# A change to a kernel

A Trainium2 kernel in raw Bass. Each change is traced through the code before it is run; then its result is given, and at the end why.

## The inputs

From the reference program:

~~~python
D_MODEL = 1024
BATCH = 1
SEQ = 512
DEPTH = 1
DEC_BATCH = 1
DEC_SEQ = 32
PAST_LEN = 128
CHUNK = 64
CONV_WIDTH = 31
D_CONV = D_MODEL
D_GMLP = D_MODEL
GMLP_CHUNK = 128
GMLP_GROUPS = 8
GMLP_GROUP_DIM = D_GMLP // GMLP_GROUPS
N_GROUPS = 4
EXPERTS_PER_GROUP = 8
N_EXPERTS = N_GROUPS * EXPERTS_PER_GROUP
TOP_K = 2
D_EXPERT = D_MODEL // 4
D_IN = 2 * D_CONV + 2 * D_GMLP + 2 * D_MODEL
EPS = 1e-6
kernel_name = "hybrid_conv_gmlp_hmoe_stream_step"
_drawn_inputs = setup_inputs
def setup_inputs(seed: int = 0) -> dict:
    key = jax.random.key(seed)
    ks = jax.random.split(key, 40)
    f32 = jnp.float32
    nrm = lambda k, shape, s: jax.random.normal(k, shape, f32) * s
    L = DEPTH
    return {
        "x_prompt": nrm(ks[0], (BATCH, SEQ, D_MODEL), 1.0),
        "x_sample": nrm(ks[1], (DEC_BATCH, DEC_SEQ, D_MODEL), 1.0),
        "cache_conv": nrm(ks[2], (L, DEC_BATCH, CONV_WIDTH - 1, D_CONV), 1.0),
        "c_prompt": nrm(ks[3], (BATCH, D_MODEL), 1.0),
        "c_sample": nrm(ks[4], (DEC_BATCH, D_MODEL), 1.0),
        "w_ada": nrm(ks[5], (L, D_MODEL, 6 * D_MODEL), 0.5 * D_MODEL ** -0.5),
        "b_ada": nrm(ks[6], (L, 6 * D_MODEL), 0.02),
        "g_norm1": 1.0 + nrm(ks[7], (L, D_MODEL), 0.02),
        "g_norm2": 1.0 + nrm(ks[8], (L, D_MODEL), 0.02),
        "w_in": nrm(ks[9], (L, D_MODEL, D_IN), D_MODEL ** -0.5),
        "b_in": nrm(ks[10], (L, D_IN), 0.02),
        "conv_w": nrm(ks[11], (L, CONV_WIDTH, D_CONV), CONV_WIDTH ** -0.5),
        "conv_b": nrm(ks[12], (L, D_CONV), 0.02),
        "ln_g": 1.0 + nrm(ks[13], (L, D_CONV), 0.02),
        "ln_b": nrm(ks[14], (L, D_CONV), 0.02),
        "w_a": nrm(ks[15], (L, D_CONV, D_MODEL), D_CONV ** -0.5),
        "v_ln_g": 1.0 + nrm(ks[16], (L, D_GMLP), 0.02),
        "v_ln_b": nrm(ks[17], (L, D_GMLP), 0.02),
        "w_s": nrm(ks[18], (L, GMLP_GROUPS, GMLP_CHUNK, GMLP_CHUNK), GMLP_CHUNK ** -0.5),
        "b_s": 1.0 + nrm(ks[19], (L, GMLP_GROUPS, GMLP_CHUNK), 0.1),
        "w_b": nrm(ks[20], (L, D_GMLP, D_MODEL), D_GMLP ** -0.5),
        "w_o": nrm(ks[21], (L, D_MODEL, D_MODEL), D_MODEL ** -0.5),
        "w_rg": nrm(ks[22], (L, D_MODEL, N_GROUPS), D_MODEL ** -0.5),
        "b_rg": nrm(ks[23], (L, N_GROUPS), 0.01),
        "w_re": nrm(ks[24], (L, D_MODEL, N_EXPERTS), D_MODEL ** -0.5),
        "b_re": nrm(ks[25], (L, N_EXPERTS), 0.01),
        "w_gate": nrm(ks[26], (L, N_EXPERTS, D_MODEL, D_EXPERT), D_MODEL ** -0.5),
        "w_up": nrm(ks[27], (L, N_EXPERTS, D_MODEL, D_EXPERT), D_MODEL ** -0.5),
        "w_down": nrm(ks[28], (L, N_EXPERTS, D_EXPERT, D_MODEL), D_EXPERT ** -0.5),
        "g_final": 1.0 + nrm(ks[29], (D_MODEL,), 0.02),
        "w_ada_f": nrm(ks[30], (D_MODEL, 2 * D_MODEL), 0.5 * D_MODEL ** -0.5),
        "b_ada_f": nrm(ks[31], (2 * D_MODEL,), 0.02),
    }
def setup_inputs(seed=0):
    import zlib
    import numpy as np
    out = dict(_drawn_inputs(seed))
    spreads = {}
    factors = {'g_norm2': 5.136,
     'b_in': 2.748,
     'conv_b': 8.0,
     'ln_g': 8.0,
     'ln_b': 8.0,
     'v_ln_g': 2.842,
     'v_ln_b': 2.873,
     'b_s': 4.05,
     'b_rg': 8.0,
     'b_re': 8.0,
     'g_final': 8.306,
     'b_ada_f': 2.812}
    for name, (base, spread) in spreads.items():
        noise = np.random.default_rng([zlib.crc32(name.encode()), seed]).standard_normal(out[name].shape)
        drawn = base * np.exp(spread * noise) if base else spread * noise
        out[name] = __import__('jax').numpy.asarray(drawn.astype(out[name].dtype))
    for name, factor in factors.items():
        out[name] = (out[name] * factor).astype(out[name].dtype)
    return out
~~~

## The kernel

This version passes the check below. Parts that the changes do not touch are left out, as marked.

~~~python
from contextlib import ExitStack
import numpy as np
import concourse.bass as bass
from concourse import mybir
F32 = mybir.dt.float32
F32R = mybir.dt.float32r
I32 = mybir.dt.int32
BF16 = mybir.dt.bfloat16
U32 = mybir.dt.uint32
ALU = mybir.AluOpType
ACT = mybir.ActivationFunctionType
AX = mybir.AxisListType.X
# ... lines 13 to 28 left out
NG, EPG, NE = 4, 8, 32
# ... lines 30 to 33 left out
NSTATIC, NWIDE = 4, 5
NDYN = NE - NSTATIC
NPAIR = (NDYN - NWIDE + 1) // 2
OWN = NSTATIC // 2 + NWIDE + NPAIR
# ... lines 38 to 41 left out
NLOG = NG + NE
# ... lines 43 to 49 left out
def build(nc, a, y_out, hist_p_out, hist_s_out, v_out):
    with ExitStack() as ctx:
# ... lines 52 to 56 left out
        def split_parts(name, at, *dims):
# ... lines 58 to 60 left out
            with ExitStack() as place:
                if at:
                    place.enter_context(nc.sbuf_tensor(f"{name}_before", [P, at], F32))
# ... lines 64 to 71 left out
        def halves_of(at, n):
            with ExitStack() as place:
                place.enter_context(nc.sbuf_tensor("b3_before", [P, at], F32))
                return place.enter_context(nc.sbuf_tensor("b3", [P, n], BF16))[:, :]
        b3 = halves_of(O_X + KT * T, D)
        arena = sb("arena", [P, ARENA])
# ... lines 78 to 99 left out
        before = view(O_U + 2560, P)
# ... lines 101 to 202 left out
        dve_step = sem("dve_step")
# ... lines 204 to 214 left out
        x1_ready, x1_sd, h2_ready, h2_ps, h2_copied = (sem(n) for n in ("x1_ready", "x1_sd", "h2_ready", "h2_ps", "h2_copied"))
        h2_stored = [sem("h2_stored0"), sem("h2_stored1")]
        log_ps, log_ready, e_ready, oh_ready, rank_ps, tab_ready, tab_ps = (sem(n) for n in ("log_ps", "log_ready", "e_ready", "oh_ready", "rank_ps", "tab_ready", "tab_ps"))
        routed = sem("routed")
        tokens_known = sem("tokens_known")
        own_tab, own_ps, owned = sem("own_tab"), sem("own_ps"), sem("owned")
        gu_full = [sem(f"gu_full{r}") for r in range(4)]
        wd_full = [sem(f"wd_full{r}") for r in range(4)]
        g_idx, s_idx = sem("g_idx"), sem("s_idx")
        gathered = [sem("gathered0"), sem("gathered1")]
        scattered = [sem("scattered0"), sem("scattered1")]
        t_ps, hg_ready, gu_done, sil_ready, he_ready, he_ps, het_ready, down_done = (sem(n) for n in ("t_ps", "hg_ready", "gu_done", "sil_ready", "he_ready", "he_ps", "het_ready", "down_done"))
        experts_done, weighed, f_sample = sem("experts_done"), sem("weighed"), sem("f_sample")
        g2_in, g2_scaled, g2_ready, y_dve = sem("g2_in"), sem("g2_scaled"), sem("g2_ready"), sem("y_dve")
        fin_in, pair_in = sem("fin_in"), [sem(f"pair_in{t}") for t in range(TT)]
        f_sum, f_sd, f_out, f_stored = (sem(n) for n in ("f_sum", "f_sd", "f_out", "f_stored"))
        OHs = sb("OHs", [P, TT, NE], BF16)
        iotaI = sb("iotaI", [P, SLOTS], I32)
        iota = sb("iota", [P, SLOTS])
        tokidI = sb("tokidI", [P, TT], I32)
        tokid = sb("tokid", [P, TT])
        valid = sb("valid", [P, TT])
        steps = sb("steps", [P, STEPS])
        lg = table(TT, NLOG)
        one_g = table(TT, NG)
        one_e = table(2, TT, EPG)
        lsel = table(2, TT, EPG)
        prod = table(2 * TT, NE)
        scr = table(TT, EPG)
        mx = table(4, TT)
        diffs = table(TT, NG + 1)
        exps = table(TT, NG + 1)
        vals = table(3, 2, TT)
        OH = table(2, TT, NE)
        rank = table(2, TT)
        cmp = table(NE, STEPS)
        cum = table(2, 2 * NE)
        outside = table(2, TT)
        ovs = table(2, TT)
        eid = table(2, TT)
        q8 = table(2 * TT, STEPS)
        rev = table(1, EPG)
        q = table(2, TT)
        tile = table(2, TT)
        off = table(2, TT)
        TOH = table(2 * TT, UNITS)
        FOH = table(2 * TT, CAP)
        R = table(2 * TT, 2 * 3 * TILES)
        un = table(TILES)
        key = table(1, NDYN)
        higher = table(NDYN, NDYN)
        place = table(8, NDYN)
        base = table(3, NE)
        owned_by = table(2, NE)
        revn = table(1, NE)
        own_col = table(2)
        is_wide = table(2, TT)
        assert at_w[0] <= ARENA
        NCONST = 14 + STEPS
        block = ctx.enter_context(nc.Block())
        def cnt(i, c, per=1, more=0):
            return c * per + more if i is None else i * per + (c * per + more)
        def col(i, c):
            return slice(c, c + 1) if i is None else ds(i + c, 1)
        def slot(t):
            return (t + 1) % 2
        def tiles(eng, first, last, step, peeled=0):
            peeled += (last + 1 - first - peeled) % 2
            for t in range(first, first + peeled):
                step(None, t, slot(t))
            first += peeled
            if first <= last:
                with eng.Fori(0, (last + 1 - first) // 2) as half:
                    i = half * 2
                    for m in range(2):
                        step(i, first + m, slot(first + m))
        def some_overflow(eng):
            eng.wait_ge(owned, 1)
            n = eng.value_load(owner[0:1, UNITS:UNITS + 1], min_val=0, max_val=OVER)
            return eng.If(n > 2 * (ALWAYS - OWN))
# ... lines 295 to 301 stand in the diff
        LOADS = len(last_use)
        def unit_of(n):
            t = min(t for t, ns in enumerate(in_tile) if n in ns)
            return 2 * (t - 1) + in_tile[t].index(n)
        def uses(n):
            return n // 4 + 1
        def later(t):
            return 2 if t % 2 == 1 else 0, -3 if t % 2 == 1 else -2
        def full(eng, n):
            eng.wait_ge(w_full[n % 2], 32 * (n // 2 - 1))
        U_A, U_V, U_U, U_G, U_YB, U_YA, U_O = 4, 12, 14, 18, 26, 30, 34
        Q_A, Q_U = 4, 12
        NGATE = 2 * KT
        NB, EARLY = 12, 3
        V_ORDER = [(0, 0), (1, 0), None, (2, 0), (3, 0), (0, 1), (1, 1), (2, 1), (3, 1)]
        V_BANK = [0, 1, 2, 4, 5, 0, 1, 2, 3]
        w_ada = a["w_ada"][0].rearrange("(k p) n -> p k n", p=P)
        w_adaf = a["w_ada_f"].rearrange("(k p) n -> p k n", p=P)
        w_in = a["w_in"][0].rearrange("(k p) n -> p k n", p=P)
        w_a = a["w_a"][0].rearrange("(k p) n -> p k n", p=P)
        w_b = a["w_b"][0].rearrange("(k p) n -> p k n", p=P)
        w_o = a["w_o"][0].rearrange("(k p) n -> p k n", p=P)
        w_gate = a["w_gate"][0].rearrange("e (p k) n -> e p (k n)", p=P)
        w_up = a["w_up"][0].rearrange("e (p k) n -> e p (k n)", p=P)
        w_down = a["w_down"][0].rearrange("e (k p) n -> e p k n", p=P)
        b_adaf = a["b_ada_f"].rearrange("(o n) -> o n", o=1)
        @block.sync
        def _(sp):
            for t in range(4):
                sp.dma_start(x[:, t, :], a["x_prompt"][0, t * P:(t + 1) * P, :]).then_inc(x_in[t], 16)
            sp.dma_start(x[0:NSAMPLE, 4, :], a["x_sample"][0]).then_inc(x_in[4], 16)
            for n in range(4):
                sp.dma_start(W1[n], w_ada[:, :, n * BLK:(n + 1) * BLK]).then_inc(ada1_in[n], 16)
            def half_load(n, src, col0):
                sp.wait_ge(w_used, n - 1)
                for m in range(2):
                    sp.dma_start(W[n % 2][:, 4 * m:4 * m + 4, :], src[:, 4 * m:4 * m + 4, col0:col0 + BLK]).then_inc(w_full[n % 2], 16)
            def unit_load(n, cols, src=w_in):
                sp.wait_ge(w_used, n - 1 if n >= U_A + 2 else n - 3)
                for m in range(2):
                    sp.dma_start(WP[n % 2][:, m], src[:, :, cols[m]:cols[m] + P]).then_inc(w_full[n % 2], 16)
            for n in range(KT):
                unit_load(U_A + n, (n * P, D + n * P))
            for n in range(2):
                half_load(U_V + n, w_in, 3 * D + n * BLK)
            for n in range(4):
                unit_load(U_U + n, [2 * D + (2 * n + m) * P for m in range(2)])
            for n in range(8):
                c0 = 5 * D if n < 4 else 4 * D
                unit_load(U_G + n, [c0 + (2 * (n % 4) + m) * P for m in range(2)])
            def branch_load(q):
                unit_load(U_YB + q, [(2 * (q % 4) + m) * P for m in range(2)], w_b if q < 4 else w_a)
            def mod_of(m):
                return (w_ada, a["b_ada"], (4 + m) * BLK) if m < 8 else (w_adaf, b_adaf, (m - 8) * BLK)
            def load_mod(m):
                src, bias, c0 = mod_of(m)
                sp.dma_start(AW[m % 2], src[:, :, c0:c0 + BLK]).then_inc(mod_in[m % 2], 16)
            def load_bias(m):
                src, bias, c0 = mod_of(m)
                sp.dma_start(brow[:, m % 2, :], bias[:, c0:c0 + BLK].to_broadcast([2, BLK])).then_inc(bias_in[m % 2], 16)
            def mod_vec(n, rows, s):
                return mod[s:s + 1, n * D:(n + 1) * D].to_broadcast([rows, D])
            branch_load(0)
            branch_load(1)
            sp.wait_ge(gated, KT)
            load_mod(0)
            sp.wait_ge(w_used, U_YB)
            load_mod(1)
            load_bias(0)
            load_bias(1)
            for j in range(NGATE):
                if j % 2 == 1 and j // 2 + 2 < 8:
                    branch_load(j // 2 + 2)
                if 3 <= j < 3 + NB - 2:
                    sp.wait_ge(mod_ps, j - 2)
                    load_mod(j - 1)
                if 4 <= j < 4 + NB:
                    m = j - 4
                    sp.wait_ge(mod_added, m + 1)
                    sp.dma_start(mod[:, (4 + m) * BLK:(5 + m) * BLK], mrow[:, m % 2, :]).then_inc(mod_stored[m % 2], 16)
# ... lines 382 to 417 left out
            def load_owned(at, r):
                at = slice(at, at + 1) if isinstance(at, int) else ds(at, 1)
                e = sp.value_load(owner[0:1, at], min_val=0, max_val=NE - 1)
# ... lines 421 to 453 left out
        def _(pe):
# ... lines 455 to 684 left out
            for t in range(TT):
                for s in range(t + 1):
                    pe.matmul(PS[:, 1, t * NE:(t + 1) * NE], beforeB[:, :] if s == t else onesB[:, :], OHs[:, s, :],
                              start=(s == 0), stop=(s == t))
            for s in range(TT):
                last = pe.matmul(PS[:, 1, TT * NE:(TT + 1) * NE], onesB[:, :], OHs[:, s, :], start=(s == 0), stop=(s == TT - 1))
# ... lines 691 to 782 left out
        def _(act):
# ... lines 784 to 830 left out
            act.dma_start(brb[:, NG:NLOG], a["b_re"].to_broadcast([P, NE])).then_inc(rt_in, 16)
# ... lines 832 to 962 left out
            def load_d(at, r):
                at = slice(at, at + 1) if isinstance(at, int) else ds(at, 1)
                e = act.value_load(owner[0:1, at], min_val=0, max_val=NE - 1)
# ... lines 966 to 1002 left out
        def _(dve):
            steps_done = [0]
            def then(ins):
                steps_done[0] += 1
                ins.then_inc(dve_step, 1)
                dve.wait_ge(dve_step, steps_done[0])
            def soon(ins):
                steps_done[0] += 1
                ins.then_inc(dve_step, 1)
# ... lines 1012 to 1021 left out
            soon(dve.tensor_reduce(pick[:, :], ident[:, :].rearrange("p (q c) -> p c q", c=NSAMPLE)[:, 0:2, :], AX, ALU.add))
# ... lines 1023 to 1053 left out
            for s in range(2):
                ins = dve.scalar_tensor_tensor(out=S1[:, s, :], in0=VT[:, COL_MOD + 2 * KT + s:COL_MOD + 4 * KT:2], scalar=1.0,
# ... lines 1056 to 1068 left out
            for r in range(3):
                dve.tensor_copy(b3[32 * r:32 * r + 1, :], rest).then_inc(bias_split, 1)
                if r < 2:
                    dve.wait_ge(bias_split, r + 1)
                    then(dve.tensor_copy(piece, b3[32 * r:32 * r + 1, :]))
                    then(dve.tensor_tensor(rest, rest, piece, ALU.subtract))
            def tile_of(buf, j, c0, n):
                return buf[:, ds(j, 1), c0:c0 + n].rearrange("p o t -> p (o t)")
            def low_u(n):
                for m in range(2):
                    dve.wait_ge(gw_high, 2 * n + m + 1)
                    dve.tensor_tensor(wL2[n % 2][:, m], WP[n % 2][:, m], wH2[n % 2][:, m], ALU.subtract).then_inc(u_split, 1)
            for i in range(0, KT, 2):
# ... lines 1082 to 1099 left out
                if i == 2:
                    dve.wait_ge(g_high, KT)
                    for j in range(KT):
                        dve.tensor_tensor(gL[:, j, :], hT[:, j, :], gH[:, j, :], ALU.subtract).then_inc(g_split, 1)
                if i == 4:
                    low_u(0)
            def add_tiles(src):
                dve.wait_ge(dve_step, steps_done[0])
                for j in range(1, KT):
                    ins = dve.tensor_tensor(rstdc[:, :], src[:, 0, :] if j == 1 else rstdc[:, :], src[:, j, :], ALU.add)
# ... lines 1110 to 1126 left out
            for t in (3, 4, 0, 1, 2):
                w = WIDTH[t]
                vt = v[0:w, t, :]
                ins = dve.tensor_scalar(vt, vt, mv[0:w, t, 0:1], vsd[0:w, t:t + 1], ALU.subtract, ALU.mult)
# ... lines 1131 to 1137 left out
            for j in range(KT):
                dve.tensor_tensor(two(cv[:, j, :]), two(cv[:, j, :]), PS[:, 6:8, 0:CH], ALU.subtract).then_inc(centred, 1)
# ... lines 1140 to 1160 left out
            def low_of(first, before, src, dst):
                for j in range(first, KT):
                    dve.wait_ge(y_high, before + j - first + 1)
                    dve.tensor_tensor(dst[:, j, 0:T], src[:, j, 0:T], yH[:, j, :], ALU.subtract).then_inc(y_split, 1)
# ... lines 1165 to 1180 left out
            def add_bias(m):
# ... lines 1182 to 1186 left out
                for q in range(4):
                    ins = dve.tensor_tensor(mrow[:, b, :], PS[NSAMPLE * q:NSAMPLE * q + 2, 4 + b, :], mrow[:, b, :] if q else brow[:, b, :], ALU.add)
# ... lines 1189 to 1194 left out
            for j in range(EARLY):
                dve.tensor_copy(yH[:, j, :], uT[:, j, :]).then_inc(y_copied, 1)
                dve.wait_ge(y_copied, j + 1)
                dve.tensor_tensor(uL[:, j, 0:T], uT[:, j, 0:T], yH[:, j, :], ALU.subtract).then_inc(y_split, 1)
# ... lines 1199 to 1224 left out
                dve.wait_ge(x1_ready, t + 1)
                dve.wait_ge(x1_sd, t + 1)
                then(dve.reciprocal(rs[0:w, t:t + 1], sd[0:w, t:t + 1]))
                if t >= 2:
                    dve.wait_ge(h2_ps, t - 1)
                    dve.wait_ge(h2_stored[t % 2], 16 * (t // 2))
                then(dve.scalar_tensor_tensor(out=h2[0:w, t % 2, :], in0=x[0:w, t, :], scalar=rs[0:w, t:t + 1], in1=a2b[s][0:w, :],
                                              op0=ALU.mult, op1=ALU.mult))
                if t == 0:
                    dve.wait_ge(mb2_in, 32)
                dve.tensor_tensor(h2[0:w, t % 2, :], h2[0:w, t % 2, :], sh2b[s][0:w, :], ALU.add).then_inc(h2_ready, 1)
            def wide(ap, *shape):
                return ap.to_broadcast(list(shape))
            def first_one(out, logits, n, best):
                then(dve.tensor_reduce(best, logits, AX, ALU.max))
                then(dve.tensor_tensor(scr[:, :, 0:n], logits, wide(best.unsqueeze(2), P, TT, n), ALU.is_equal))
                then(dve.tensor_tensor(scr[:, :, 0:n], scr[:, :, 0:n], wide(rev[:, 0:1, EPG - n:EPG], P, TT, n), ALU.mult))
                then(dve.tensor_reduce(mx[:, 3, :], scr[:, :, 0:n], AX, ALU.max))
                then(dve.tensor_tensor(out, scr[:, :, 0:n], wide(mx[:, 3, :].unsqueeze(2), P, TT, n), ALU.is_equal))
            soon(dve.tensor_scalar(rev[:, 0, :], iota[:, 0:EPG], -1.0, float(EPG), ALU.mult, ALU.add))
            for k in range(2):
                soon(dve.tensor_scalar(vals[:, 0, k, :], tokid[:, :], 1.0, None, ALU.add))
                soon(dve.tensor_scalar(vals[:, 1, k, :], tokid[:, :], 1.0, float(k * T + 1), ALU.mult, ALU.add))
                soon(dve.tensor_scalar(outside[:, k, :], valid[:, :], -float(UNITS), float(UNITS), ALU.mult, ALU.add))
            soon(dve.memset(cum, 0.0))
            soon(dve.tensor_scalar(revn[:, 0, :], iota[:, 0:NE], -1.0, float(NE - 1), ALU.mult, ALU.add))
            soon(dve.tensor_copy(base[:, 0, :], iota[:, 0:NE]))
            soon(dve.memset(base[:, 1, :], 0.0))
            soon(dve.tensor_scalar(own_col[:, 1:2], tokid[:, 0:1], -2.0 * OWN, None, ALU.add))
            then(dve.memset(lg, 0.0))
            dve.wait_ge(log_ps, 1)
            soon(dve.tensor_tensor(lg[:, 0:4, :], PS[:, 4, 0:4 * NLOG].rearrange("p (t n) -> p t n", n=NLOG),
                                   wide(brb[:, :].unsqueeze(1), P, 4, NLOG), ALU.add))
            then(dve.tensor_tensor(lg[0:NSAMPLE, 4, :], PS[0:NSAMPLE, 4, 4 * NLOG:5 * NLOG], brb[0:NSAMPLE, :], ALU.add))
            groups = lg[:, :, 0:NG]
            first_one(one_g, groups, NG, mx[:, 0, :])
            soon(dve.tensor_tensor(diffs[:, :, 0:NG], groups, wide(mx[:, 0, :].unsqueeze(2), P, TT, NG), ALU.subtract))
            picked = prod.rearrange("p (g t) e -> p g t e", g=2)
            for g in range(NG):
                one = wide(one_g[:, :, g:g + 1], P, TT, EPG)
                (then if g == NG - 1 else soon)(
                    dve.tensor_tensor(picked[:, 0, :, g * EPG:(g + 1) * EPG], lg[:, :, NG + g * EPG:NG + (g + 1) * EPG], one, ALU.mult))
            then(dve.tensor_tensor(picked[:, 1, :, 0:2 * EPG], picked[:, 0, :, 0:2 * EPG], picked[:, 0, :, 2 * EPG:NE], ALU.add))
            then(dve.tensor_tensor(lsel[:, 0], picked[:, 1, :, 0:EPG], picked[:, 1, :, EPG:2 * EPG], ALU.add))
            first_one(one_e[:, 0], lsel[:, 0], EPG, mx[:, 1, :])
            then(dve.scalar_tensor_tensor(out=lsel[:, 1], in0=one_e[:, 0], scalar=-3.0e38, in1=lsel[:, 0], op0=ALU.mult, op1=ALU.add))
            first_one(one_e[:, 1], lsel[:, 1], EPG, mx[:, 2, :])
            dve.tensor_tensor(diffs[:, :, NG], mx[:, 2, :], mx[:, 1, :], ALU.subtract).then_inc(log_ready, 1)
            then(dve.tensor_tensor(one_g, one_g, wide(valid[:, :].unsqueeze(2), P, TT, NG), ALU.mult))
            for g in range(NG):
                for k in range(2):
                    ins = dve.tensor_tensor(OH[:, k, :, g * EPG:(g + 1) * EPG], one_e[:, k], wide(one_g[:, :, g:g + 1], P, TT, EPG), ALU.mult)
                    (then if (g, k) == (NG - 1, 1) else soon)(ins)
            dve.tensor_tensor(OHs[:, :, :], OH[:, 0], OH[:, 1], ALU.add).then_inc(oh_ready, 1)
            pair_oh = OH.rearrange("p k t e -> p (k t) e")
            flat = {n: ap.rearrange("p a b -> p (a b)") for n, ap in
                    (("rank", rank), ("ovs", ovs), ("eid", eid), ("q", q), ("tile", tile), ("off", off), ("outside", outside), ("is_wide", is_wide))}
            def dot(out, with_e):
                then(dve.tensor_tensor(prod, pair_oh, wide(with_e.unsqueeze(1), P, 2 * TT, NE), ALU.mult))
                then(dve.tensor_reduce(out, prod, AX, ALU.add))
            dve.wait_ge(e_ready, 1)
            then(dve.tensor_reduce(mx[:, 0, :], exps[:, :, 0:NG], AX, ALU.add))
            then(dve.scalar_tensor_tensor(out=mx[:, 0, :], in0=exps[:, :, NG], scalar=1.0, in1=mx[:, 0, :], op0=ALU.add, op1=ALU.mult))
            then(dve.reciprocal(vals[:, 2, 0, :], mx[:, 0, :]))
            soon(dve.tensor_tensor(vals[:, 2, 1, :], vals[:, 2, 0, :], exps[:, :, NG], ALU.mult))
            dve.wait_ge(rank_ps, 1)
            earlier = PS[:, 1, 0:TT * NE].rearrange("p (t e) -> p t e", e=NE)
            for k in range(2):
                soon(dve.tensor_tensor(prod[:, k * TT:(k + 1) * TT, :], OH[:, k], earlier, ALU.mult))
            then(dve.tensor_tensor(cmp, wide(PS[:, 1, TT * NE:(TT + 1) * NE].unsqueeze(2), P, NE, STEPS),
                                   wide(steps[:, :].unsqueeze(1), P, NE, STEPS), ALU.is_gt))
            soon(dve.scalar_tensor_tensor(out=key[:, 0, :], in0=PS[:, 1, TT * NE + NSTATIC:(TT + 1) * NE], scalar=float(NE), in1=revn[:, 0, NSTATIC:NE],
                                          op0=ALU.mult, op1=ALU.add))
            soon(dve.tensor_reduce(cum[:, 0, NE:2 * NE], cmp, AX, ALU.add))
            then(dve.tensor_reduce(flat["rank"], prod, AX, ALU.add))
            then(dve.tensor_tensor(higher, wide(key[:, 0:1, :], P, NDYN, NDYN), wide(key[:, 0, :].unsqueeze(2), P, NDYN, NDYN), ALU.is_gt))
            rnk, right, alone, j, low, both, add, first = (place[:, n, :] for n in range(8))
            then(dve.tensor_reduce(j, higher, AX, ALU.add))
            soon(dve.tensor_scalar(first, j, 1.0, None, ALU.is_lt))
            then(dve.scalar_tensor_tensor(out=rnk, in0=j, scalar=float(NWIDE), in1=j, op0=ALU.is_ge, op1=ALU.add))
# ... lines 1305 to 1318 stand in the diff
            while step < NE:
                then(dve.tensor_tensor(cum[:, 1 - at, NE:2 * NE], cum[:, at, NE:2 * NE], cum[:, at, NE - step:2 * NE - step], ALU.add))
                at, step = 1 - at, 2 * step
            upto, before_it = cum[:, at, NE:2 * NE], cum[:, at, NE - 1:2 * NE - 1]
            soon(dve.scalar_tensor_tensor(out=owned_by[:, 0, :], in0=base[:, 1, :], scalar=-64.0, in1=base[:, 0, :], op0=ALU.mult, op1=ALU.add))
            then(dve.scalar_tensor_tensor(out=base[:, 2, :], in0=before_it, scalar=2.0 * OWN - 1.0, in1=base[:, 1, :], op0=ALU.add, op1=ALU.subtract))
            then(dve.scalar_tensor_tensor(out=owned_by[:, 0, :], in0=owned_by[:, 0, :], scalar=tokid[:, 0:1], in1=iota[:, 0:NE], op0=ALU.is_equal, op1=ALU.mult))
            then(dve.scalar_tensor_tensor(out=owned_by[:, 1, :], in0=upto, scalar=own_col[:, 1:2], in1=owned_by[:, 0, :], op0=ALU.is_le, op1=ALU.add))
            soon(dve.tensor_reduce(own_col[:, 0:1], owned_by[:, 1, :], AX, ALU.add))
            dot(flat["ovs"], base[:, 2, :])
            dve.sem_inc(own_tab)
            soon(dve.tensor_scalar(flat["off"], flat["eid"], 128.0, None, ALU.is_ge))
            then(dve.tensor_tensor(q8, wide(flat["rank"].unsqueeze(2), P, 2 * TT, STEPS), wide(steps[:, :].unsqueeze(1), P, 2 * TT, STEPS), ALU.is_ge))
            then(dve.scalar_tensor_tensor(out=flat["is_wide"], in0=flat["eid"], scalar=64.0, in1=flat["off"], op0=ALU.is_ge, op1=ALU.add))
            soon(dve.scalar_tensor_tensor(out=flat["eid"], in0=flat["is_wide"], scalar=-64.0, in1=flat["eid"], op0=ALU.mult, op1=ALU.add))
            then(dve.tensor_reduce(flat["q"], q8, AX, ALU.add))
            soon(dve.scalar_tensor_tensor(out=flat["off"], in0=flat["q"], scalar=-float(CAP), in1=flat["rank"], op0=ALU.mult, op1=ALU.add))
            soon(dve.tensor_tensor(flat["ovs"], flat["ovs"], flat["eid"], ALU.subtract))
            then(dve.tensor_tensor(flat["is_wide"], flat["q"], flat["is_wide"], ALU.is_gt))
            soon(dve.tensor_tensor(flat["eid"], flat["eid"], flat["outside"], ALU.add))
            then(dve.tensor_tensor(flat["ovs"], flat["ovs"], flat["is_wide"], ALU.mult))
            then(dve.tensor_tensor(flat["eid"], flat["eid"], flat["q"], ALU.add))
            then(dve.tensor_tensor(flat["tile"], flat["eid"], flat["ovs"], ALU.add))
            soon(dve.tensor_tensor(FOH, wide(flat["off"].unsqueeze(2), P, 2 * TT, CAP), wide(iota[:, 0:CAP].unsqueeze(1), P, 2 * TT, CAP), ALU.is_equal))
            then(dve.tensor_tensor(TOH, wide(flat["tile"].unsqueeze(2), P, 2 * TT, UNITS), wide(iota[:, 0:UNITS].unsqueeze(1), P, 2 * TT, UNITS), ALU.is_equal))
            def rows_of_table(n):
                what = vals[:, n].rearrange("p k t -> p (k t)")
                for h in range(2):
                    at = (3 * h + n) * TILES
                    ins = dve.tensor_tensor(R[:, :, at:at + TILES], TOH[:, :, h::2], wide(what.unsqueeze(2), P, 2 * TT, TILES), ALU.mult)
                    if h == 0 or n == 1:
                        soon(ins)
                    else:
                        ins.then_inc(tab_ready, 1)
            rows_of_table(0)
            rows_of_table(1)
            rows_of_table(2)
            soon(dve.tensor_copy(owner[0:1, UNITS:UNITS + 1], upto[0:1, NE - 1:NE]))
            dve.wait_ge(tab_ps, 1)
            then(dve.tensor_scalar(un[0:SLOTS, :], PS[0:SLOTS, 2, 0:TILES], 0.0, 4096.0, ALU.is_equal, ALU.mult))
            dve.scalar_tensor_tensor(out=tokI[:, :], in0=PS[0:SLOTS, 2, 0:TILES], scalar=-1.0, in1=un[0:SLOTS, :],
                                     op0=ALU.add, op1=ALU.add).then_inc(tokens_known, 1)
            dve.wait_ge(tab_ps, 2)
            then(dve.tensor_copy(wsel[:, 0, :], PS[0:SLOTS, 6, TILES:2 * TILES]))
            then(dve.scalar_tensor_tensor(out=wsel[:, 1, :], in0=PS[0:SLOTS, 2, 0:TILES], scalar=float(NPROMPT + 1), in1=wsel[:, 0, :],
                                          op0=ALU.is_ge, op1=ALU.mult))
            soon(dve.tensor_tensor(wsel[:, 0, :], wsel[:, 0, :], wsel[:, 1, :], ALU.subtract))
            dve.wait_ge(tokens_known, 1)
            dve.scalar_tensor_tensor(out=pairI[:, :], in0=PS[0:SLOTS, 6, 0:TILES], scalar=-1.0, in1=un[0:SLOTS, :],
                                     op0=ALU.add, op1=ALU.add).then_inc(routed, 1)
            dve.wait_ge(routed, 1)
            dve.wait_ge(own_ps, 1)
            then(dve.tensor_scalar(owner[0:1, 0:UNITS], PS[0:1, 3, 0:UNITS], float(NE - 1), None, ALU.min))
            dve.sem_inc(owned)
            def take_rows(i, t, b):
                dve.wait_ge(t_ps, cnt(i, t))
                dve.tensor_copy(hG[:, b, 512:1024], PS[:, 1, :]).then_inc(hg_ready, 1)
            def gate_hidden(i, t):
                dve.wait_ge(sil_ready, cnt(i, t))
                dve.tensor_tensor(he, PS[:, 2, DE:2 * DE], sil, ALU.mult).then_inc(he_ready, 1)
            def take_hidden(i, t):
                dve.wait_ge(he_ps, cnt(i, t))
                dve.tensor_copy(heT.rearrange("p k s -> p (k s)"), PS[:, 3, 0:2 * SLOTS]).then_inc(het_ready, 1)
            def select_g2(i, t, b):
                dve.wait_ge(g2_scaled, cnt(i, t))
                dve.scalar_tensor_tensor(out=gsel[b], in0=g2b[1], scalar=wsel[:, 1, col(i, t - 1)], in1=gsel[b],
                                         op0=ALU.mult, op1=ALU.add).then_inc(g2_ready, 1)
            def weigh(i, t, b):
                dve.wait_ge(g2_ready, cnt(i, t))
                dve.wait_ge(down_done, cnt(i, t))
                if t >= 3:
                    dve.wait_ge(scattered[b], cnt(i, t, 8, -8 * (1 + b)))
                dve.tensor_tensor(Y[:, b, :], PS[:, 4 + 2 * b:6 + 2 * b, :].rearrange("p h n -> p (h n)"), gsel[b], ALU.mult).then_inc(y_dve, 1)
            def expert_tile(i, t, b):
                gate_hidden(i, t)
                take_rows(i, t + 1, 1 - b)
                weigh(i, t - 1, 1 - b)
                take_hidden(i, t)
                select_g2(i, t, b)
            def expert_tiles(first, last, peeled):
# ... lines 1399 to 1434 left out
        def _(pool):
# ... lines 1436 to 1440 left out
            pool.affine_select(out=ident[:, :], in_=ident[:, :], compare_op=ALU.not_equal, fill=1.0, base=0,
                               pattern=[[-1, P]], channel_multiplier=1).then_inc(consts, 1)
            pool.affine_select(out=before, in_=before, compare_op=ALU.is_gt, fill=0.0, base=0,
                               pattern=[[1, P]], channel_multiplier=-1).then_inc(consts, 1)
            pool.affine_select(out=valid[:, :], in_=valid[:, :], compare_op=ALU.is_gt, fill=0.0, base=T,
                               pattern=[[-P, TT]], channel_multiplier=-1).then_inc(consts, 1)
            pool.iota(iotaI[:, :], pattern=[[1, SLOTS]], base=0, channel_multiplier=0).then_inc(consts, 1)
            pool.iota(tokidI[:, :], pattern=[[P, TT]], base=0, channel_multiplier=1).then_inc(consts, 1)
# ... lines 1449 to 1453 left out
            for m in range(STEPS):
                pool.memset(steps[:, m:m + 1], float(CAP * (m + 1))).then_inc(consts, 1)
            pool.memset(aF[:, :, 0:HIST], 0.0).then_inc(aF_written, 4)
            pool.wait_ge(ws_in, 16)
            for h in range(KT):
                pool.affine_select(out=wsR[:, h, :], in_=wsR[:, h, :], compare_op=ALU.is_ge, fill=0.0, base=0,
                                   pattern=[[-1, P]], channel_multiplier=1).then_inc(ws_masked, 1)
            def low_gate(q):
                for m in range(2):
                    pool.wait_ge(gw_high, KT + 2 * q + m + 1)
                    pool.tensor_tensor(wL2[q % 2][:, m], WP[q % 2][:, m], wH2[q % 2][:, m], ALU.subtract).then_inc(gw_split, 1)
# ... lines 1465 to 1543 left out
~~~

## The check

Each version is built for the chip and then run in the instruction-level simulator with its race detector on. The run must end, and the outputs must be finite and agree with the reference within bounds. A version can fail by a data race, a semaphore race, a deadlock, NaN or inf, wrong values, a read of memory that it has not written, or a refusal by the build. The simulator fills memory that was never written with NaN and refuses most reads of bytes that still belong to an earlier tile.

## Change 1, to the kernel above

~~~diff
--- before.py
+++ after.py
@@ -295,7 +295,7 @@
         in_tile = [[]]
         for t in range(1, ALWAYS + 1):
             first = in_tile[-1][-1] + 1 if t > 1 else 0
-            alone = 2 < t <= 2 + 2 * NWIDE and t % 2 == 1
+            alone = t in (3, 7, 10, 13, 16)
             again = t == 4
             in_tile.append([first] if alone else [first - again, first + 1 - again])
         last_use = {n: t for t, ns in enumerate(in_tile) for n in ns}
@@ -1305,14 +1305,21 @@
             soon(dve.tensor_scalar(right, rnk, float(NWIDE + NPAIR), None, ALU.is_ge))
             then(dve.tensor_scalar(alone, rnk, float(NWIDE), None, ALU.is_lt))
             soon(dve.tensor_tensor(base[:, 1, NSTATIC:NE], alone, first, ALU.add))
-            soon(dve.scalar_tensor_tensor(out=add, in0=alone, scalar=float(4 * NWIDE - 2), in1=right, op0=ALU.mult, op1=ALU.add))
+            soon(dve.scalar_tensor_tensor(out=add, in0=base[:, 1, NSTATIC:NE], scalar=64.0, in1=right, op0=ALU.mult, op1=ALU.add))
             then(dve.scalar_tensor_tensor(out=j, in0=right, scalar=-float(NPAIR), in1=rnk, op0=ALU.mult, op1=ALU.add))
-            then(dve.tensor_scalar(low, j, 4.0, -float(4 * NWIDE - 6), ALU.mult, ALU.add))
-            soon(dve.tensor_tensor(cum[:, 0, NE:2 * NE], cum[:, 0, NE:2 * NE], base[:, 1, :], ALU.subtract))
-            then(dve.tensor_scalar(both, j, 2.0, 4.0, ALU.mult, ALU.add))
+            soon(dve.scalar_tensor_tensor(out=add, in0=first, scalar=-2.0, in1=add, op0=ALU.mult, op1=ALU.add))
+            soon(dve.tensor_scalar(low, j, 4.0, 10.0, ALU.mult, ALU.add))
+            soon(dve.tensor_scalar(both, j, 2.0, 6.0 - 2 * NWIDE, ALU.mult, ALU.add))
+            soon(dve.tensor_scalar(rnk, j, float(NWIDE + 3), None, ALU.is_ge))
+            then(dve.tensor_scalar(first, j, float(NWIDE + 5), None, ALU.is_ge))
+            soon(dve.tensor_tensor(low, low, alone, ALU.mult))
+            soon(dve.scalar_tensor_tensor(out=rnk, in0=j, scalar=float(NWIDE + 7), in1=rnk, op0=ALU.is_ge, op1=ALU.add))
+            soon(dve.scalar_tensor_tensor(out=first, in0=j, scalar=float(NWIDE + 9), in1=first, op0=ALU.is_ge, op1=ALU.add))
+            then(dve.tensor_tensor(cum[:, 0, NE:2 * NE], cum[:, 0, NE:2 * NE], base[:, 1, :], ALU.subtract))
             soon(dve.tensor_scalar(cum[:, 0, NE:2 * NE], cum[:, 0, NE:2 * NE], 0.0, None, ALU.max))
-            soon(dve.scalar_tensor_tensor(out=add, in0=base[:, 1, NSTATIC:NE], scalar=64.0, in1=add, op0=ALU.mult, op1=ALU.add))
-            then(dve.tensor_tensor(both, both, low, ALU.min))
+            soon(dve.tensor_tensor(add, add, low, ALU.add))
+            then(dve.tensor_tensor(first, first, rnk, ALU.add))
+            then(dve.scalar_tensor_tensor(out=both, in0=first, scalar=2.0, in1=both, op0=ALU.mult, op1=ALU.add))
             then(dve.tensor_tensor(base[:, 0, NSTATIC:NE], both, add, ALU.add))
             dot(flat["eid"], base[:, 0, :])
             at, step = 0, 1
~~~

### Trace

1. Hunks.
 - Hunk 1: `alone = t in (3, 7, 10, 13, 16)` alters `in_tile`, and through it `last_use`, `LOADS` and `unit_of`, which set the weight-ring order.
 - Hunk 2 is DVE arithmetic on the `place` rows (`rnk, right, alone, j, low, both, add, first`), on `base[:, 1]`, `base[:, 0]` and `cum[:, 0]`. It alters the grouping of `soon` and `then`. It touches no PSUM bank and no semaphore other than `dve_step`.

2. `in_tile`, old. NSTATIC=4, NWIDE=5, NDYN=28, NPAIR=12, OWN=19. Tile 1 is [0,1], tile 2 is [2,3], tile 3 is [4], tile 4 is [4,5], tile 5 is [6], and tile 11 is [15]. Every later tile is a pair.
 New: tile 3 is [4], 4 is [4,5], 5 is [6,7], 6 is [8,9], 7 is [10], 8 is [11,12], 9 is [13,14], 10 is [15], 13 is [20], 16 is [25], 17 is [26,27], 19 is [30,31]. There are five single tiles and one repeat in both versions, so 2*19-6 = 32 loads are made through tile 19 either way.

3. Does `later(t)` still fit? After the last single tile, the first load of tile t is 2t-8. For odd t this is 2 mod 4 with use count (t-3)/2. For even t it is 0 mod 4 with use count (t-2)/2. That agrees with `2 if t % 2 == 1 else 0` and `-3 ... -2`. It holds from tile 12 in the old pattern and from tile 17 in the new one. `some_overflow` compares with `ALWAYS - OWN`, which suggests ALWAYS is at least 19, so tiles above ALWAYS fit. Whether any rolled loop covers tiles 12 to 16 lies in left-out lines; no fault is shown.

4. Do the new unit numbers match the new tiles? The preceding lines give `rnk = j + (j >= 5)`. After `j = rnk - 12*right`, the pair index runs from 5 to 16. For wide experts `both + low` is (2j-4)+(4j+10) = 6j+6: 6, 12, 18, 24, 30. The first gets -2, giving 4. Units 4, 12, 18, 24, 30 belong to tiles 3, 7, 10, 13, 16, which matches.
 Pairs: j=5 gives 6 (tile 4), 6 gives 8, 7 gives 10, 8 gives 12+2=14 (tile 8), 9 gives 16, 10 gives 16+4=20 (tile 11), 11 gives 22, 12 gives 20+6=26 (tile 14), 13 gives 28, 14 gives 24+8=32 (tile 17), 15 gives 34, 16 gives 28+8=36 (tile 19). `right` adds 1. All twelve pair tiles agree.

5. Does the 64-coded width survive? `base[:, 1]` is 2 for the first expert and 1 for the other wide ones. The largest uncoded unit is 37, below 64; the first is 128+4. The tests `>= 128` and `>= 64` decode 2 and 1, and `owned_by` subtracts 64 times `base[:, 1]`. The intended values are correct.

6. Now the ordering on the DVE. `then` increments `dve_step` and executes `dve.wait_ge(dve_step, steps_done[0])`. The printed body of `soon` increments only and has no wait; lines after 1011 are left out. The surrounding code uses `soon` where the next instruction does not need the result.
 The group opens after `then(dve.tensor_scalar(alone, rnk, float(NWIDE), None, ALU.is_lt))`. Call the count there K; everything through K is complete.
 - K+1: `soon(dve.tensor_tensor(base[:, 1, NSTATIC:NE], alone, first, ALU.add))` writes 28 fp32 elements per partition.
 - K+2: `soon(dve.scalar_tensor_tensor(out=add, in0=base[:, 1, NSTATIC:NE], scalar=64.0, in1=right, ...))` reads those same 28 elements.
 - K+3: `then(... out=j ...)` waits for K+3, after both have been issued.

7. Is there any wait between K+1 and K+2? The only wait in the group is that of K+3. In the removed line, `add` took `in0=alone`, complete at K, and the read of `base[:, 1, NSTATIC:NE]` for the factor 64 came after two further `then` calls. The change moved that read directly behind the write. The Trainium skill, on the Vector engine, says that the pipeline drain does not make a same-engine read after write safe, and reports the tail of a just-written tile read stale by the following operation. With only 28 elements, the whole operand may lie within such a tail. This read after write is unordered. The stale bytes would be the zeros from `dve.memset(base[:, 1, :], 0.0)`, losing the width code.

8. Remaining groups.
 - `add` is updated after K+3, so its own value is ordered.
 - `low`, `both`, `rnk` and `first` each read `j`, ordered by K+3. The write of `first` follows its read by the `add` update in the same group, a write after read on an in-order engine. The Trainium skill does not say more about that form; the finding does not lean on it.
 - The next group reads `low`, `rnk` and `first` after a `then`, and `cum` minus `base[:, 1]` likewise comes after waits.
 - `cum` max, `add + low` and `first + rnk` touch separate rows and read completed ones. `both` and `base[:, 0]` each follow a `then`.
 - All operands are fp32 in SBUF, in rows already allocated.

9. Weighing. The unit map and ring counts close by arithmetic. The unseen loop peeling stays a lesser doubt. The read in step 7 is unordered on every schedule, with no semaphore between the adjacent writer and reader. The forecast is that the race detector reports a data race on `base[:, 1, NSTATIC:NE]` before any output is compared.

Verdict before the run: it fails with a data race (chance of passing: 5 in 100).

### Result

The version failed with a data race.

~~~text
RaceCondition: Single-core race (core 0)
READ(arena) without proper synchronization with prior op WRITE(arena) which is DVE instruction #588, but this READ is only synchronized with DVE instructions through #587.
Prior Instruction I-7597 : DVE TensorTensor wait:S[dve_step]>=157 out=[dt.float32@arena_set+39710:[[40912, 128], [1, 28]]] in=[dt.float32@arena_set+39506:[[40912, 128], [1, 28]], dt.float32@arena_set+39646:[[40912, 128], [1, 28]]] op=AluOpType.add  update:S[dve_step]++1
Current Instruction I-7598 : DVE TensorScalarPtr out=[dt.float32@arena_set+39618:[[40912, 128], [1, 28]]] in=[dt.float32@arena_set+39710:[[40912, 128], [1, 28]], 64, dt.float32@arena_set+39478:[[40912, 128], [1, 28]]] op0=AluOpType.mult reverse0=False op1=AluOpType.add reverse1=False apply_transpose=False is_tensor_scalar_addr=False is_scalar_tensor_tensor=True is_tensor_tensor_scan=False negate_second_output=False  update:S[dve_step]++1
~~~

## Trying a fix

Steps 6 and 7 found this fault: I-7597, DVE instruction #588, writes base[:, 1, NSTATIC:NE] at 39710, and I-7598 reads it synchronized only through #587. The repair must supply a wait between them; `then` on the writer does so without moving any arithmetic.

~~~diff
--- before.py
+++ after.py
@@ -1305,5 +1305,5 @@
             soon(dve.tensor_scalar(right, rnk, float(NWIDE + NPAIR), None, ALU.is_ge))
             then(dve.tensor_scalar(alone, rnk, float(NWIDE), None, ALU.is_lt))
-            soon(dve.tensor_tensor(base[:, 1, NSTATIC:NE], alone, first, ALU.add))
+            then(dve.tensor_tensor(base[:, 1, NSTATIC:NE], alone, first, ALU.add))
             soon(dve.scalar_tensor_tensor(out=add, in0=base[:, 1, NSTATIC:NE], scalar=64.0, in1=right, op0=ALU.mult, op1=ALU.add))
             then(dve.scalar_tensor_tensor(out=j, in0=right, scalar=-float(NPAIR), in1=rnk, op0=ALU.mult, op1=ALU.add))
~~~

The writer keeps its one increment of `dve_step`, and the wait now completes it before `add` reads the row. No count or space changes. The later printed groups read only rows that an earlier `then` completed; rewriting `first` after its read stays in queue order. The remaining risk is that a left-out peeled loop does not reach tile 16, which would show as wrong weights or a deadlock; a pass is still more likely. Chance of passing: 80 in 100.

The patched version failed with a data race.

~~~text
RaceCondition: Single-core race (core 0)
WRITE(arena) without proper synchronization with prior op READ(arena) which is DVE instruction #591, but this WRITE is only synchronized with DVE instructions through #590.
Prior Instruction I-7602 : DVE TensorScalarPtr wait:S[dve_step]>=160 out=[dt.float32@arena_set+39618:[[40912, 128], [1, 28]]] in=[dt.float32@arena_set+39646:[[40912, 128], [1, 28]], -2, dt.float32@arena_set+39618:[[40912, 128], [1, 28]]] op0=AluOpType.mult reverse0=False op1=AluOpType.add reverse1=False apply_transpose=False is_tensor_scalar_addr=False is_scalar_tensor_tensor=True is_tensor_tensor_scan=False negate_second_output=False  update:S[dve_step]++1
[cut]
~~~

### A second try, on top of the first

The first fault is gone, and another that it hid now shows. The first forecast wrongly took queue order as enough for a write after a read. I-7602, DVE #591, is the update of `add` with `in0=first`: it waits for `dve_step` 160 and reads the row at 39646. The message is cut before the writing instruction, which is synchronized only through #590. The printed order gives it: `low`, `both`, `rnk`, then `first` rewritten by the test of `j` against `NWIDE + 5`, with no wait since the update of `add`. Change 1 set this off by reusing `first` in that group. The repair must complete the read before the rewrite. `then` on the update of `add` does that; the other rows in the printed groups are read and rewritten across waits.

~~~diff
--- before.py
+++ after.py
@@ -1308,5 +1308,5 @@
             soon(dve.scalar_tensor_tensor(out=add, in0=base[:, 1, NSTATIC:NE], scalar=64.0, in1=right, op0=ALU.mult, op1=ALU.add))
             then(dve.scalar_tensor_tensor(out=j, in0=right, scalar=-float(NPAIR), in1=rnk, op0=ALU.mult, op1=ALU.add))
-            soon(dve.scalar_tensor_tensor(out=add, in0=first, scalar=-2.0, in1=add, op0=ALU.mult, op1=ALU.add))
+            then(dve.scalar_tensor_tensor(out=add, in0=first, scalar=-2.0, in1=add, op0=ALU.mult, op1=ALU.add))
             soon(dve.tensor_scalar(low, j, 4.0, 10.0, ALU.mult, ALU.add))
             soon(dve.tensor_scalar(both, j, 2.0, 6.0 - 2 * NWIDE, ALU.mult, ALU.add))
~~~

The new wait covers #591 before `low`, `both`, `rnk` and `first` are issued, so the rewrite of `first` follows a finished read. `rnk` was last read before an earlier wait. In the next two groups each row is touched by one instruction only, apart from `alone`, `j` and `base[:, 1]`, which are only read. The increment count is unchanged. What remains is a left-out tile loop that may not match the new single tiles; that keeps the chance below certainty. Chance of passing: 85 in 100.

The patched version passed the check.

The run confirms that both waits are enough for the check, and that the new tile pattern passes with them; it was not run on a chip. The patch cures both faults and keeps all of the change's arithmetic. It adds two waits: one between the write of `base[:, 1, NSTATIC:NE]` and `add`, and one between the `-2.0` update and `low`. The fears about a peeled loop were guesses at left-out lines. No further printed place needs mending.

## Why change 1 failed

The deciding rule comes from the messages and the printed helpers. A DVE read of a DVE result needs an explicit drain or a semaphore wait that covers the write, in this group a wait on `dve_step`. `then` emits one; the printed part of `soon` only increments.

In the kernel before the change, `add` at that place read `alone`, and three `then` calls, those of `j`, `low` and `both`, stood before the read of `base[:, 1, NSTATIC:NE]` for the factor 64.

The second rule is that the check asks the same of a write after a read: a row may be rewritten only once a wait or an explicit drain covers its earlier reader, queue order notwithstanding. Before the change no printed line of this group rewrote `first`.

A chip is likely harmed by the first fault (not run). The Trainium skill's Vector engine page reports stale reads of a tile's tail just behind its write, and a stale width code would misplace an expert's units. Those measured cases are reads after writes, so they show no harm from the second fault, and the second wait may answer only the check.

The trace in hindsight. The forecast was right about the failure it named. Steps 6 and 7 decided it, by finding the unwaited pair on `base[:, 1, NSTATIC:NE]`.

Step 8 found the rewrite of `first` behind its read and set it aside because the engine is in order. The run of the first try shows that the check rejects that form, so the change held a second fault. The first try's forecast made the same slip.

Step 7 has a false count: the old read "came after two further `then` calls". Three stood between: `j`, `low` and `both`. Only the `cum` subtraction read `base[:, 1, :]` after two.

Step 1 lists `LOADS` among the things altered, which is false if ALWAYS is at least 19: by step 2's own count there are as many loads either way. The unit arithmetic of steps 2 to 5 recounts correctly. Step 6 rested on a `soon` whose following lines are left out; the message shows I-7598 without a wait, which settles that. Step 3 left the value of ALWAYS and the rolled-loop peeling open. The failing run does not settle them, but the patched version keeps the new `in_tile` and passed the simulator.

To carry over. When DVE instructions are regrouped between `soon` and `then`, check each moved or re-pointed read for a wait that covers its producer, and each rewritten row for a wait that covers its last reader. For this check, adjacency on the Vector queue provides neither.
